# A change to a kernel

A Trainium2 kernel in Tile. Each change is traced through the code before it is run; then its result is given, and at the end why.

## The inputs

From the reference program:

~~~python
D_MODEL = 1024
BATCH = 1
SEQ = 512
DEPTH = 1
CHUNK = 64
MIX_WIDTH = D_MODEL
CONV_W = MIX_WIDTH // 2
LRU_W = MIX_WIDTH - CONV_W
N_CONV_HEADS = 8
N_LRU_HEADS = 8
CONV_HD = CONV_W // N_CONV_HEADS
LRU_HD = LRU_W // N_LRU_HEADS
SHORT_CONV_K = 3
LRU_CONV_K = 4
LRU_C = 8.0
N_IN = 3 * CONV_W + 2 * LRU_W
PEER_HEADS = 8
PEER_TOPK = 16
N_KEYS = 128
N_EXPERTS = N_KEYS * N_KEYS
PEER_DK = 128
PEER_DK_HALF = PEER_DK // 2
PEER_BLOCK = 128
EPS = 1e-6
MIX_WIDTH_2 = D_MODEL
MOBA_WIDTH = MIX_WIDTH_2 // 2
MOBA_HEAD_DIM = 64
MOBA_HEADS = MOBA_WIDTH // MOBA_HEAD_DIM
MOBA_BLOCK = 256
MOBA_TOPK = 3
QUERY_CHUNK = 128
GDN_WIDTH = MIX_WIDTH_2 - MOBA_WIDTH
GDN_HEAD_DIM = 128
GDN_HEADS = GDN_WIDTH // GDN_HEAD_DIM
GDN_CONV = 4
GDN_CHUNK = 64
IN_SPLITS = (MOBA_WIDTH,) * 4 + (GDN_WIDTH,) * 4 + (GDN_HEADS, GDN_HEADS)
IN_WIDTH = sum(IN_SPLITS)
RMS_EPS = 1e-6
NEG_INF = -1e30
_drawn_inputs = setup_inputs
def setup_inputs(seed=0):
    out = dict(first_inputs(seed))
    for name, value in second_inputs(seed + 1).items():
        if name != "x":
            out[name + "_2"] = value
    return out
def setup_inputs(seed=0):
    import zlib
    import numpy as np
    out = dict(_drawn_inputs(seed))
    spreads = {}
    factors = {'norm1_g': 3.989, 'b_r': 8.0, 'b_i': 8.0, 'gn_a': 7.615, 'gn_b': 7.588, 'norm2_g': 5.241}
    for name, (base, spread) in spreads.items():
        noise = np.random.default_rng([zlib.crc32(name.encode()), seed]).standard_normal(out[name].shape)
        drawn = base * np.exp(spread * noise) if base else spread * noise
        out[name] = __import__('jax').numpy.asarray(drawn.astype(out[name].dtype))
    for name, factor in factors.items():
        out[name] = (out[name] * factor).astype(out[name].dtype)
    return out
~~~

## The kernel

This version passes the check below. Parts that the changes do not touch are left out, as marked.

~~~python
import math
from contextlib import ExitStack
import numpy as np
import concourse.bass as bass
import concourse.tile as tile
from concourse import mybir
F32 = mybir.dt.float32
F32R = mybir.dt.float32r
F16 = mybir.dt.float16
I32 = mybir.dt.int32
U32 = mybir.dt.uint32
AF = mybir.ActivationFunctionType
OP = mybir.AluOpType
AX = mybir.AxisListType
PSUM = bass.MemoryType.PSUM
DRAM = bass.MemoryType.DRAM
P = 128
T = 512
D = 1024
KC = 8
NK = 128
HP = 8
TK = 16
TD = 384
GT = 32
NG = TD // GT
GN = 4
NF = 16
LAG = 50
HELD = 3
OG = 8
WRAW = 2
GRATE = 2.8
GRATE2 = 1.3
EPS = 1e-6
BIG = 1e30
GSCALE = 2.0 ** 14
_COLS = {}
# ... lines 39 to 46 left out
NCOLS = _n
_CA = {}
# ... lines 49 to 52 left out
NCA = _n
_CB = {}
# ... lines 55 to 58 left out
NCB = _n
def _shape_constants():
    p = np.arange(P)
    ca = np.zeros((P, NCA), np.float32)
    ca[:, slice(*_CA["ident"])] = np.eye(P)
    ca[:, slice(*_CA["ones"])] = 1.0
    ca[:, slice(*_CA["iota"])] = p[None, :]
    ca[:, _CA["misc"][0]] = EPS
    ca[:, _CA["misc"][0] + 1] = 1.0
# ... lines 68 to 70 left out
    low = p[:, None] >= p[None, :]
    cb[:, slice(*_CB["mnegT"])] = np.where(low.T, 0.0, -BIG)
    cb[:, slice(*_CB["tri"])] = low.T
    k = np.arange(-384, 128)
    rel = (k[None, :] - p[:, None]).astype(np.float32)
    cb[:, slice(*_CB["alibi"])] = np.where(rel <= 0, rel, -BIG)
    for n in range(7):
        b = 1 << n
# ... lines 79 to 85 left out
def _split(k, src, H, L):
    nc = k.nc
    copy = nc.scalar.activation(out=H, in_=src, func=AF.Copy)
    nc.vector.tensor_tensor(out=L, in0=src, in1=H.bitcast(F32), op=OP.subtract)
    return copy
def _mm3(k, ps, lH, lL, rH, rL, start, stop):
    nc = k.nc
    nc.tensor.matmul(out=ps, lhsT=lH, rhs=rH, start=start, stop=False)
    nc.tensor.matmul(out=ps, lhsT=lH, rhs=rL, start=False, stop=False)
    return nc.tensor.matmul(out=ps, lhsT=lL, rhs=rH, start=False, stop=stop)
OHB = 2
PLAN = [(18, 8), (18, 56), (12, 32)]
ORDER = [20, 16, 24, 21, 17, 25, 22, 18, 26, 23, 19, 27, 0, 4, 8, 12, 1, 5, 9, 13, 2, 6, 10, 14, 3, 7, 11, 15, 28, 29, 30, 31]
class _Weights:
    def __init__(self, k, srcs):
        self.k, self.srcs, self.raw, self.parts = k, srcs, [], []
    def get(self):
        k = self.k
        while self.srcs and len(self.raw) < 2:
            self.load()
        while self.raw and len(self.parts) < 2:
            self.split()
        return self.parts.pop(0)
    def first(self):
        self.load()
        self.split()
    def load(self):
        k = self.k
        t = k.wp.tile([P, KC, P], F32, name="wraw", tag="wraw", bufs=WRAW)
        k.nc.sync.dma_start(out=t, in_=self.srcs.pop(0))
        self.raw.append(t)
    def split(self):
        k = self.k
        H = k.wp.tile([P, KC, P], F32R, name="wH", tag="wH", bufs=2)
        L = k.wp.tile([P, KC, P], F32R, name="wL", tag="wL", bufs=2)
        self.last = _split(k, self.raw.pop(0), H, L)
        if self.srcs:
            self.load()
        self.parts.append((H, L))
def _token_sums(k, pps, groups, tag, bufs):
    nc = k.nc
    ps = pps.tile([P, T], F32, name="ps_ts", tag=tag, bufs=bufs)
    for i, sq in enumerate(groups):
        for tb in range(4):
            for m, q in enumerate(sq):
                nc.tensor.matmul(out=ps[:, i * 4 + tb:i * 4 + tb + 1], lhsT=q[:, tb * P:(tb + 1) * P],
                                 rhs=k.ones[:, 0:1], start=m == 0, stop=m == len(sq) - 1)
    return ps[:, 0:4 * len(groups)]
def _rstd(k, out, src, scale):
    k.nc.scalar.activation(out=out, in_=src, func=AF.Sqrt, scale=scale, bias=k.eps)
    k.nc.vector.reciprocal(out=out, in_=out)
def _row_of(k, pool, pps, vals, tag, bufs):
    nc = k.nc
    dg = pool.tile([P, 4, P], F32, name="dg", tag="dg", bufs=2)
    nc.vector.tensor_tensor(out=dg, in0=k.ident.rearrange("p (o n) -> p o n", o=1).broadcast_to([P, 4, P]),
                            in1=vals.rearrange("p (b o) -> p b o", o=1).broadcast_to([P, 4, P]), op=OP.mult)
    ps = pps.tile([P, T], F32, name="ps_row", tag=tag, bufs=bufs)
    nc.tensor.matmul(out=ps, lhsT=k.ones, rhs=dg.rearrange("p a b -> p (a b)"), start=True, stop=True)
    return ps
def _row_by_transposes(k, pps, block, tag, bufs):
    ps = pps.tile([P, 4, P], F32, name="ps_row", tag=tag, bufs=bufs)
    for tb in range(4):
        k.row_end = k.nc.tensor.transpose(ps[:, tb, :], block(tb), k.ident)
    return ps.rearrange("p a b -> p (a b)")
def _log1p_of_exp(k, pool, e, n, name):
    nc = k.nc
    z = pool.tile([P, n], F32, name=name + "_z", bufs=1)
    z2 = pool.tile([P, n], F32, name=name + "_z2", bufs=1)
    p = pool.tile([P, n], F32, name=name + "_p", bufs=1)
# ... lines 155 to 164 left out
def _softplus(k, pool, x, n, name):
    return _softplus_of(k, pool, x, _exp_of_minus_abs(k, pool, x, n, name), n, name)
def _exp_of_minus_abs(k, pool, x, n, name):
    a = pool.tile([P, n], F32, name=name + "_a", bufs=1)
    k.nc.scalar.activation(out=a, in_=x, func=AF.Abs)
    k.nc.scalar.activation(out=a, in_=a, func=AF.Exp, scale=-1.0)
    return a
def _softplus_of(k, pool, x, a, n, name):
    p = _log1p_of_exp(k, pool, a, n, name)
    k.nc.vector.scalar_tensor_tensor(out=p, in0=x, scalar=0.0, in1=p, op0=OP.max, op1=OP.add)
    return p
def _modulation_column(k, w, cb, n):
    o = k.ada[:, n:n + 1]
    k.nc.vector.scalar_tensor_tensor(out=w, in0=w, scalar=1.0, in1=cb, op0=OP.mult, op1=OP.mult, accum_out=o)
    return o
def _phase1(k):
    nc, tc, I = k.nc, k.tc, k.I
    with tc.tile_pool(name="p1", bufs=1, reuse_waits="tile") as p1, \
         tc.tile_pool(name="ps1", bufs=1, space=PSUM, reuse_waits="tile") as pps:
        def tile_(name, tag, bufs, shape=(P, T), dt=F32):
            return p1.tile(list(shape), dt, name=name, tag=tag, bufs=bufs)
        def bank(tag, bufs, shape=(P, T)):
            return pps.tile(list(shape), F32, name="ps_" + tag, tag=tag, bufs=bufs)
        c1 = p1.tile([1, D], F32, name="c1")
        nc.sync.dma_start(out=c1, in_=I["c"].rearrange("(o d) -> o d", o=1))
        xT = p1.tile([P, KC, T], F32, name="xT")
# ... lines 191 to 193 left out
        root = p1.tile([P, 1], F32, name="root")
# ... lines 195 to 197 left out
        cb = p1.tile([P, D], F32, name="cb")
        for h in range(2):
            ps = bank("gp", 2)
            nc.tensor.matmul(out=ps, lhsT=k.ones[0:1, :], rhs=c1[:, h * T:(h + 1) * T], start=True, stop=True)
            nc.scalar.activation(out=cb[:, h * T:(h + 1) * T], in_=ps, func=AF.Copy)
        warm = bank("gp", 2)
        def keep_busy(n):
            for i in range(n):
                nc.tensor.matmul(out=warm[:, 0:3 * P], lhsT=k.ones, rhs=k.busy, start=True, stop=True)
        keep_busy(3)
        def ada(s, dc):
            w = tile_("wada", "wada", 3, (P, D))
            nc.sync.dma_start(out=w, in_=I["wada"][s * 8 + dc])
            return _modulation_column(k, w, cb, s * 8 + dc)
        def ada_group(s, after):
            with tc.issue_after(after.ins):
                for dc in range(KC):
                    ada(s, dc)
            o = k.ada[:, s * 8:s * 8 + 8]
            nc.vector.tensor_tensor(out=o, in0=o, in1=k.col("b_ada", s * 8, 8), op=OP.add)
            return o
        sqs = []
        def add_square(dc, last):
            sq = tile_("sq8", ("th", "gc")[dc // 4], 4)
            nc.scalar.activation(out=sq, in_=xT[:, dc, :], func=AF.Square)
            sqs.append(sq)
            if 0 < dc <= last:
                return nc.vector.tensor_tensor(out=sqs[0], in0=sqs[0], in1=sq, op=OP.add)
        def rms_row(last):
            r = tile_("rms", "rms", 2, (P, 4))
            sums = _token_sums(k, pps, [[q] for q in sqs[0:1] + sqs[last + 1:]], "np", 2)
            if last < KC - 1:
                nc.vector.tensor_copy(out=r, in_=sums[:, 4:8])
                nc.vector.tensor_tensor(out=r, in0=r, in1=sums[:, 0:4], op=OP.add)
                sums = r
            _rstd(k, r, sums, 1.0 / D)
            sqs.clear()
            return _row_by_transposes(k, pps, lambda tb: r[:, tb:tb + 1].broadcast_to([P, P]), "np", 2)
        for dc in range(KC):
            added = add_square(dc, KC - 1)
        G1 = p1.tile([P, 8], F32, name="G1")
        nc.vector.scalar_tensor_tensor(out=G1, in0=k.col("b_ada", 8, 8), scalar=1.0, in1=k.col("norm1_g"),
                                       op0=OP.add, op1=OP.mult)
        row = tile_("rrow", "rrow", 1)
# ... lines 242 to 245 left out
        with tc.issue_after(k.row_end.ins):
            keep_busy(2)
        nc.scalar.activation(out=row, in_=rps, func=AF.Copy)
        hH, hL = k.new_hid()
        A1 = p1.tile([P, 8], F32, name="A1")
        first = [bank(*b) for b in (("zp", 4),) * 4 + (("np", 2), ("gp", 2)) * 2]
        for dc in range(KC):
# ... lines 253 to 255 left out
            A = A1[:, dc:dc + 1]
# ... lines 257 to 274 left out
            with tc.issue_after(scaled.ins):
                H, L = k.weights.get()
# ... lines 277 to 283 left out
        wri = p1.tile([P, 2, 4, P], F32, name="wri")
        nc.sync.dma_start(out=wri, in_=I["wri"])
        def zchunk(m):
            H, L = k.weights.get()
            ps = bank("zp", 4)
            for kc in range(KC):
                _mm3(k, ps, H[:, kc, :], L[:, kc, :], hH[:, kc, :], hL[:, kc, :], kc == 0, kc == KC - 1)
            return ps
        def conv(o, src, n, w, j, bias):
            wc = lambda i: k.col(w, i * 4 + j, 1)
            if bias is not None:
                nc.scalar.activation(out=o, in_=src, func=AF.Identity, scale=wc(n), bias=bias)
            else:
                nc.scalar.activation(out=o, in_=src, func=AF.Copy, scale=wc(n))
            for i in range(n - 1, -1, -1):
                z = n - i
                k.conv_end = nc.vector.scalar_tensor_tensor(out=o[:, z:T], in0=src[:, 0:T - z], scalar=wc(i),
                                                            in1=o[:, z:T], op0=OP.mult, op1=OP.add)
            return o
        xr = first[0:4]
        xc, rr, ii, tt, aa, gc = [], [], [], [], [], []
        for j in range(4):
            with tc.issue_after(k.conv_end.ins) if j else ExitStack():
                xc.append(conv(tile_("xc", "xc", 4), xr[j], 3, "conv_b", j, k.col("conv_b_b", j, 1)))
            gc.append(tile_("gcv", "gc", 4))
            nc.scalar.activation(out=gc[j], in_=first[4 + j], func=AF.Copy)
        with tc.issue_after(k.conv_end.ins):
            kc_ = _softplus_of(k, p1, k.neglam, ke, 4, "lru_k")
        nc.vector.tensor_scalar(out=kc_, in0=kc_, scalar1=8.0, scalar2=None, op0=OP.mult)
        nkc = p1.tile([P, 4], F32, name="nkc")
        nc.vector.tensor_scalar(out=nkc, in0=kc_, scalar1=-1.0, scalar2=None, op0=OP.mult)
        conv_b_end = k.conv_end
        for j in range(4):
            for g, lst, b in ((0, rr, "b_r"), (1, ii, "b_i")):
                ps = bank(("gp", "np")[g], 2)
                nc.tensor.matmul(out=ps, lhsT=wri[:, g, j, :], rhs=xc[j], start=True, stop=True)
                o = tile_("gate", "gate%d" % g, 4)
                gate = nc.scalar.activation(out=o, in_=ps, func=AF.Sigmoid, bias=k.col(b, j, 1))
# ... lines 322 to 347 left out
        def headnorm(ys, gname, m0):
            ps = bank("np", 2, (P, 4, 4, 2))
            ys = list(ys())
            for j, y in enumerate(ys):
                sq = tile_("sq", "sq", 2)
                nc.scalar.activation(out=sq, in_=y, func=AF.Square)
                for tb in range(4):
                    nc.tensor.matmul(out=ps[:, j, tb, :], lhsT=sq[:, tb * P:(tb + 1) * P], rhs=heads2,
                                     start=True, stop=True)
            r = tile_("hnr", "hnr", 2, (P, 4, 4, 2))
            _rstd(k, r, ps, 1.0 / 64)
            for j, y in enumerate(ys):
                rb = tile_("rb", "rb", 2, (P, 4, 2, 64))
                nc.scalar.activation(out=rb, func=AF.Copy,
                                     in_=r[:, j].rearrange("p b (n o) -> p b n o", o=1).broadcast_to([P, 4, 2, 64]))
                row = _row_by_transposes(k, pps, lambda tb: rb[:, tb].rearrange("p n o -> p (n o)"), "gp", 2)
# ... lines 364 to 366 left out
        def branch_b():
            for j in range(4):
                ps = zchunk(16 + j)
                g = tile_("gg", "gg", 4)
                with tc.issue_after(gate.ins):
                    nc.scalar.activation(out=g, in_=ps, func=AF.Gelu_apprx_tanh)
                nc.vector.tensor_tensor(out=hs[j], in0=hs[j], in1=g, op=OP.mult)
                yield hs[j]
        def branch_a():
            for j in range(4):
                ps = zchunk(j)
                nc.vector.tensor_tensor(out=cv[j], in0=cv[j], in1=ps, op=OP.mult)
                yield cv[j]
# ... lines 380 to 382 left out
        A2 = p1.tile([P, 8], F32, name="A2")
        nc.vector.scalar_tensor_tensor(out=A2, in0=sc2, scalar=1.0, in1=k.col("norm2_g"), op0=OP.add, op1=OP.mult)
        xa = []
        for m in range(KC):
            if m % 4 == 0:
                wo = [bank("zp", 4) for j in range(4)]
                for n in range(4):
                    H, L = k.weights.get()
# ... lines 391 to 397 left out
                                           op0=OP.mult, op1=OP.add)
            nc.sync.dma_start(out=k.x1d[m], in_=xT[:, m, :])
            add_square(m, KC - 2)
            xa.append(tile_("xa", ("gate0", "gate1")[m // 4], 4))
            nc.scalar.activation(out=xa[m], in_=xT[:, m, :], func=AF.Copy, scale=A2[:, m:m + 1])
        row = rms_row(KC - 2)
        k.h2H, k.h2L = k.new_hid()
        parts = []
        for dc in range(KC):
            t, sh = xa[dc], sh2[:, dc:dc + 1]
            H = k.h2H[:, dc, :]
            with tc.issue_after(parts[dc - 2].ins) if dc > 1 else ExitStack():
                nc.vector.tensor_tensor(out=t, in0=t, in1=row, op=OP.mult)
            nc.scalar.activation(out=H, in_=t, func=AF.Identity, bias=sh)
            parts.append(nc.vector.scalar_tensor_tensor(out=k.h2L[:, dc, :], in0=t, scalar=sh, in1=H.bitcast(F32),
                                                        op0=OP.add, op1=OP.subtract))
def _top16(k, pool, src, n, vals, idx):
    nc = k.nc
    work = pool.tile([P, NK], F32, name="work", tag="work", bufs=2)[:, 0:n]
    nc.vector.max(out=vals[:, 0:8], in_=src)
    nc.vector.match_replace(out=work, in_to_replace=vals[:, 0:8], in_values=src, imm_value=-3.0e38)
    nc.vector.max_index(out=idx[:, 0:8], in_max=vals[:, 0:8], in_values=src)
    nc.vector.max(out=vals[:, 8:16], in_=work)
    nc.vector.max_index(out=idx[:, 8:16], in_max=vals[:, 8:16], in_values=work)
def _lookup(k, pool, sel, table, out):
    nc = k.nc
    eq = pool.tile([P, TK, P], F16, name="eq", tag="eq", bufs=1)
    for s in range(TK):
        nc.vector.tensor_scalar(out=eq[:, s, :], in0=sel, scalar1=float(s), scalar2=None, op0=OP.is_equal)
    nc.vector.tensor_tensor(out=eq.rearrange("p s (r h) -> p s r h", h=HP),
                            in0=eq.rearrange("p s (r h) -> p s r h", h=HP),
                            in1=table.rearrange("p s (o h) -> p s o h", o=1).broadcast_to([P, TK, TK, HP]), op=OP.mult)
    for n in (8, 4, 2):
        nc.vector.tensor_tensor(out=eq[:, 0:n, :], in0=eq[:, 0:n, :], in1=eq[:, n:2 * n, :], op=OP.add)
    nc.vector.tensor_tensor(out=out, in0=eq[:, 0, :], in1=eq[:, 1, :], op=OP.add)
def _route(k, pool, ts, ti, i1, i2, g):
    nc = k.nc
    cand = pool.tile([P, HP, 112], F32, name="cand", tag="eq", bufs=1)
    s0 = ts[:, :, 0, :].rearrange("p h (a o) -> p h a o", o=1)
    s1 = ts[:, :, 1, :].rearrange("p h (o b) -> p h o b", o=1)
    nc.vector.tensor_tensor(out=cand[:, :, 0:64].rearrange("p h (a b) -> p h a b", b=16),
                            in0=s0[:, :, 0:4, :].broadcast_to([P, HP, 4, 16]),
                            in1=s1.broadcast_to([P, HP, 4, 16]), op=OP.add)
    nc.vector.tensor_tensor(out=cand[:, :, 64:112].rearrange("p h (a b) -> p h a b", b=4),
                            in0=s0[:, :, 4:16, :].broadcast_to([P, HP, 12, 4]),
                            in1=s1[:, :, :, 0:4].broadcast_to([P, HP, 12, 4]), op=OP.add)
    best = pool.tile([P, HP, TK], F32, name="best", tag="best", bufs=1)
    pos = pool.tile([P, HP, TK], U32, name="pos", tag="pos", bufs=1)
    for h in range(HP):
        _top16(k, pool, cand[:, h, :], 112, best[:, h, :], pos[:, h, :])
    def small(name, dt=F32):
        return pool.tile([P, HP, TK], dt, name=name, tag=name, bufs=1)
    posf, ge = small("posf"), small("ge")
    nc.vector.tensor_copy(out=posf, in_=pos)
    nc.vector.tensor_scalar(out=ge, in0=posf, scalar1=64.0, scalar2=None, op0=OP.is_ge)
    fl = []
    for name, op, arg in (("sh4", OP.logical_shift_right, 4), ("sh2", OP.logical_shift_right, 2),
                          ("an15", OP.bitwise_and, 15), ("an3", OP.bitwise_and, 3)):
        u = small("dec_u", U32)
        nc.vector.tensor_scalar(out=u, in0=pos, scalar1=arg, scalar2=None, op0=op)
        f = small(name)
        nc.vector.tensor_copy(out=f, in_=u)
        fl.append(f)
    kh = lambda t: t.rearrange("p (r h) -> p h r", h=HP)
    sel = []
    for a, b, off, name in ((fl[0], fl[1], -12.0, "sel1"), (fl[2], fl[3], 0.0, "sel2")):
        nc.vector.scalar_tensor_tensor(out=b, in0=b, scalar=off, in1=a, op0=OP.add, op1=OP.subtract)
        nc.vector.tensor_tensor(out=b, in0=b, in1=ge, op=OP.mult)
        o = pool.tile([P, P], F16, name=name, tag=name, bufs=1)
        nc.vector.tensor_tensor(out=kh(o), in0=a, in1=b, op=OP.add)
        sel.append(o)
    for c, out in ((0, i1), (1, i2)):
        tab = pool.tile([P, TK, HP], F16, name="tab", tag="tab", bufs=1)
        nc.vector.tensor_copy(out=tab.rearrange("p s h -> p h s"), in_=ti[:, :, c, :])
        _lookup(k, pool, sel[c], tab, out)
    top = best[:, :, 0:1].broadcast_to([P, HP, TK])
    e, sm = small("e"), pool.tile([P, HP], F32, name="esum", tag="esum", bufs=1)
    nc.vector.tensor_tensor(out=e, in0=best, in1=top, op=OP.subtract)
    nc.scalar.activation(out=e, in_=e, func=AF.Exp)
    nc.vector.tensor_reduce(out=sm, in_=e, axis=AX.X, op=OP.add)
    nc.vector.reciprocal(out=sm, in_=sm)
    nc.vector.tensor_tensor(out=kh(g), in0=e, in1=sm.rearrange("p (h o) -> p h o", o=1).broadcast_to([P, HP, TK]),
                            op=OP.mult)
def _peer(k, psum):
    nc, tc, I = k.nc, k.tc, k.I
    sb = ExitStack()
    pa = sb.enter_context(tc.tile_pool(name="pa", bufs=1, reuse_waits="tile"))
    rctx = ExitStack()
    pr = rctx.enter_context(tc.tile_pool(name="pr", bufs=1, side="right", reuse_waits="tile"))
    psS = psum.enter_context(tc.tile_pool(name="psS", bufs=2, space=PSUM, reuse_waits="tile"))
    k.psS = psS
    ring = {}
    gd = [k.dr.tile([NG, P, n, GT], F32, name="gd%d" % n) for n in (NF, NK - NF)]
    h2H, h2L = k.h2H, k.h2L
    sc0 = k.dr.tile([HP, P, 2 * NK], F32, name="sc0")
    ts = [pr.tile([P, HP, 2, TK], F32, name="ts0")]
    ti = [pr.tile([P, HP, 2, TK], U32, name="ti0")]
    def s_chunk(c, after=None):
        H, L = k.weights.get()
        ps = psS.tile([P, TD], F32, name="psS", tag="S")
        for kc in range(KC):
            with tc.issue_after(after.ins) if after and kc == 0 else ExitStack():
                _mm3(k, ps, H[:, kc, :], L[:, kc, :], h2H[:, kc, P:T], h2L[:, kc, P:T], kc == 0, kc == KC - 1)
        r = pa.tile([P, TD], F32, name="ring", tag="ring", bufs=LAG)
        nc.scalar.activation(out=r, in_=ps, func=AF.Gelu)
        ring[c] = r
    def topk(b, h, sc):
        for c in range(2):
            _top16(k, pr, sc[:, c * NK:(c + 1) * NK], NK, ts[b][:, h, c, :], ti[b][:, h, c, :])
    def routed(b):
        i1 = pr.tile([P, P], F32, name="i1", tag="i1", bufs=1)
        i2 = pr.tile([P, P], F32, name="i2", tag="i2", bufs=1)
        g = pr.tile([P, P], F32, name="g", tag="g", bufs=1)
        _route(k, pr, ts[b], ti[b], i1, i2, g)
        return i1, i2, g
    with ExitStack() as bctx:
        pb = bctx.enter_context(tc.tile_pool(name="pb", bufs=1, reuse_waits="tile"))
        psX = bctx.enter_context(tc.tile_pool(name="psX", bufs=6, space=PSUM, reuse_waits="tile"))
        iota = pb.tile([P, NK], F16, name="iota")
        nc.vector.tensor_copy(out=iota, in_=k.iota)
        for b in (1, 2, 3):
            ts.append(pb.tile([P, HP, 2, TK], F32, name="ts%d" % b))
            ti.append(pb.tile([P, HP, 2, TK], U32, name="ti%d" % b))
        def scores(h, q, sk):
            for b in (1, 2, 3, 0):
                ps = psX.tile([P, T], F32, name="ps_sc", tag="x")
                nc.tensor.matmul(out=ps[:, :2 * NK], lhsT=q[:, b * P:(b + 1) * P], rhs=sk,
                                 start=True, stop=True)
                s = pq.tile([P, 2 * NK], F32, name="sc", tag="sc", bufs=3)
                nc.scalar.activation(out=s, in_=ps[:, :2 * NK], func=AF.Copy)
                if b == 0:
                    nc.sync.dma_start(out=sc0[h], in_=s)
                else:
                    topk(b, h, s)
        qctx = ExitStack()
        pq = qctx.enter_context(tc.tile_pool(name="pq", bufs=1, reuse_waits="tile"))
        last = None
        W = [k.weights.get() for h in range(2)]
        qs = [psX.tile([P, T], F32, name="ps_q", tag="x") for h in range(2)]
        for kc in range(KC):
            for (H, L), ps in zip(W, qs):
                _mm3(k, ps, H[:, kc, :], L[:, kc, :], h2H[:, kc, :], h2L[:, kc, :], kc == 0, kc == KC - 1)
        for h in range(HP):
            if h < 2:
                ps = qs[h]
            else:
                H, L = k.weights.get()
                ps = psX.tile([P, T], F32, name="ps_q", tag="x")
                for kc in range(KC):
                    _mm3(k, ps, H[:, kc, :], L[:, kc, :], h2H[:, kc, :], h2L[:, kc, :], kc == 0, kc == KC - 1)
            sk = pq.tile([P, 2 * NK], F32, name="sk", tag="sk", bufs=2)
            nc.sync.dma_start(out=sk, in_=I["sk"][:, h, :])
            q = pq.tile([P, T], F32, name="q", tag="q", bufs=2)
            nc.scalar.activation(out=q, in_=ps, func=AF.Copy)
            if last:
                scores(*last)
            last = h, q, sk
        scores(*last)
        qctx.close()
        po = bctx.enter_context(tc.tile_pool(name="po", bufs=1, reuse_waits="tile"))
        def twice(t):
            return t.rearrange("p (c o) -> p c o", o=1).broadcast_to([P, t.shape[1], 2])
        def route(b):
            ps = psX.tile([P, T], F32, name="ps_t", tag="x")
            for n, t in enumerate(routed(b)):
                nc.tensor.transpose(ps[:, n * P:(n + 1) * P], t, k.ident)
            iT = po.tile([P, 2 * P, 2], F16, name="iT", tag="iT", bufs=2)
            nc.scalar.activation(out=iT, in_=twice(ps[:, 0:2 * P]), func=AF.Copy)
            gs = po.tile([P, P], F32, name="gs", tag="gs", bufs=2)
            nc.vector.tensor_scalar(out=gs, in0=ps[:, 2 * P:3 * P], scalar1=GSCALE, scalar2=None, op0=OP.mult)
            gHL = po.tile([P, 2 * P, 2], F16, name="gHL", tag="gHL", bufs=2)
            nc.vector.tensor_copy(out=gHL[:, 0:P, :], in_=twice(gs))
            nc.vector.tensor_tensor(out=gs, in0=gs, in1=gHL[:, 0:P, 0], op=OP.subtract)
            nc.vector.tensor_copy(out=gHL[:, P:, :], in_=twice(gs))
            return iT, gHL, gs
        def spread(b, iT, gHL, gL):
            def onehots(o, in0, vals, op):
                return nc.vector.tensor_tensor(
                    out=o.rearrange("p t (x o) -> p t x o", o=2), in0=in0, op=op,
                    in1=vals.rearrange("p t (x o) -> p t x o", x=1).broadcast_to([P, o.shape[1], NK // 2, 2]))
            io = iota.rearrange("p (t x o) -> p t x o", t=1, o=2).broadcast_to([P, OG, NK // 2, 2])
            for gq in range(P // GT):
                st = po.tile([P, NK, GT], F32, name="st", tag="st", bufs=2)
                for to in range(0, GT, OG):
                    t0 = gq * GT + to
                    A, E, B0, B1 = (po.tile([P, OG, NK], F16, name=n, tag=n, bufs=OHB if n != "ohE" else 1)
                                    for n in ("ohA", "ohE", "ohB0", "ohB1"))
                    onehots(A, io, iT[:, t0:t0 + OG, :], OP.is_equal)
                    onehots(E, io, iT[:, P + t0:P + t0 + OG, :], OP.is_equal)
                    Ev = E.rearrange("p t (x o) -> p t x o", o=2)
                    last = onehots(B0, Ev, gHL[:, t0:t0 + OG, :], OP.mult)
                    onehots(B1[:, 0:OG // 2, :], Ev[:, 0:OG // 2], gHL[:, P + t0:P + t0 + OG // 2, :], OP.mult)
                    for j in range(OG // 2, OG):
                        nc.scalar.activation(out=B1[:, j, :], in_=E[:, j, :], func=AF.Copy, scale=gL[:, t0 + j:t0 + j + 1])
                    k.after_spread = last
                    for j0 in range(0, OG, 4):
                        ps = psX.tile([P, 4, NK], F32, name="ps_g", tag="x")
                        for j in range(4):
                            for n, B in enumerate((B0, B1)):
                                k.spread_end = nc.tensor.matmul(out=ps[:, j, :], lhsT=A[:, j0 + j, :],
                                                                rhs=B[:, j0 + j, :], start=n == 0, stop=n == 1)
                        o = to + j0
                        nc.scalar.activation(out=st[:, :, o:o + 4], in_=ps.rearrange("p t n -> p n t"),
                                             func=AF.Copy, scale=1.0 / GSCALE)
                for part, cs in zip(gd, (slice(0, NF), slice(NF, NK))):
                    nc.scalar.dma_start(out=part[(b - 1) * (P // GT) + gq], in_=st[:, cs, :])
        r1 = route(1)
        r2 = route(2)
        spread(1, *r1)
        r3 = route(3)
        spread(2, *r2)
        spread(3, *r3)
        for c in range(LAG):
            s_chunk(c, k.spread_end if c >= LAG - HELD else None)
    pc = sb.enter_context(tc.tile_pool(name="pc", bufs=1, reuse_waits="tile"))
    psV = psum.enter_context(tc.tile_pool(name="psV", bufs=1, space=PSUM, reuse_waits="tile"))
    pv = [[psV.tile([P, 512], F32, name="pv%d%d" % (b, h)) for h in range(2)] for b in range(3)]
    uidx = pc.tile([P, P], I32, name="uidx")
    vidx = pc.tile([P, P], I32, name="vidx")
    act0 = pc.tile([P, P], F32, name="act0")
    h2tok = pc.tile([P, D], F32, name="h2tok")
    g0 = pc.tile([P, P], F32, name="g0")
    def tokens_of_block0():
        f = pc.tile([P, KC, P], F32, name="h2f", tag="vraw", bufs=3)
        nc.vector.tensor_tensor(out=f, in0=h2H[:, :, 0:P].bitcast(F32), in1=h2L[:, :, 0:P].bitcast(F32), op=OP.add)
        for hf in range(2):
            ps = psS.tile([P, 4, P], F32, name="ps_h", tag="S")
            for j in range(4):
                nc.tensor.transpose(ps[:, j, :], f[:, hf * 4 + j, :], k.ident)
            nc.scalar.activation(out=h2tok[:, hf * 512:(hf + 1) * 512], in_=ps.rearrange("p a b -> p (a b)"),
                                 func=AF.Copy)
    def gather_route():
        i1, i2, g = routed(0)
        for a, b, o in ((i1, i2, uidx), (i2, i1, vidx)):
            f = pc.tile([P, P], F32, name="fidx", tag="fidx", bufs=1)
            nc.vector.scalar_tensor_tensor(out=f, in0=a, scalar=float(NK), in1=b, op0=OP.mult, op1=OP.add)
            nc.vector.tensor_copy(out=o, in_=f)
        nc.vector.tensor_copy(out=g0, in_=g)
    def gather(n):
        row = k.px.tile([P, D], F32, name="row", tag="row", bufs=4)
        if n < P:
            nc.gpsimd.indirect_dma_start(out=row, out_offset=None, in_=I["uN"],
                                         in_offset=bass.IndirectOffsetOnAxis(ap=uidx[:, n:n + 1], axis=0))
            nc.vector.scalar_tensor_tensor(out=row, in0=row, scalar=1.0, in1=h2tok, op0=OP.mult, op1=OP.mult,
                                           accum_out=act0[:, n:n + 1])
            if n == P - 1:
                nc.scalar.activation(out=act0, in_=act0, func=AF.Gelu)
                nc.vector.tensor_tensor(out=act0, in0=act0, in1=g0, op=OP.mult)
            return
        n -= P
        nc.gpsimd.indirect_dma_start(out=row, out_offset=None, in_=k.vrows,
                                     in_offset=bass.IndirectOffsetOnAxis(ap=vidx[:, n:n + 1], axis=0))
        if n == 0:
            k.acc0 = k.px.tile([P, D], F32, name="acc0")
            nc.vector.tensor_scalar(out=k.acc0, in0=row, scalar1=act0[:, 0:1], scalar2=None, op0=OP.mult)
# ... lines 653 to 655 left out
    def row_tile(name):
        return k.px.tile([P, D], F32, name=name, tag="row", bufs=4)
    gn, n5, due = 0, 0, 0.0
    g4 = None
    for c in range(NK):
        if c % GN == 0:
            g4 = pc.tile([P, NG, GN, GT], F32, name="g4", tag="g4", bufs=2)
            src, c0 = (gd[0], c) if c < NF else (gd[1], c - NF)
            nc.sync.dma_start(out=g4, in_=src[:, :, c0:c0 + GN, :].rearrange("g p n t -> p g n t"))
        vraw = pc.tile([P, D], F32, name="vraw", tag="vraw", bufs=3)
        nc.sync.dma_start(out=vraw, in_=I["vR"][c])
        vH = pc.tile([P, D], F32R, name="vH", tag="vH", bufs=2)
        vL = pc.tile([P, D], F32R, name="vL", tag="vL", bufs=2)
# ... lines 669 to 672 left out
        cH = pc.tile([P, TD], F32R, name="cH", tag="cH", bufs=2)
        cL = pc.tile([P, TD], F32R, name="cL", tag="cL", bufs=2)
        _split(k, r, cH, cL)
        for b in range(3):
            bs = slice(b * P, (b + 1) * P)
            first, last = c == 0, c == NK - 1
            for h in range(2):
                nc.tensor.matmul(out=pv[b][h], lhsT=cH[:, bs], rhs=vH[:, h * 512:(h + 1) * 512],
# ... lines 681 to 684 left out
            for h in range(2):
                nc.tensor.matmul(out=pv[b][h], lhsT=cL[:, bs], rhs=vH[:, h * 512:(h + 1) * 512],
                                 start=False, stop=last)
        if c + LAG < NK:
            s_chunk(c + LAG)
        if c < 4:
            with tc.issue_after(k.after_spread.ins):
                for h in (2 * c, 2 * c + 1):
                    s = pr.tile([P, 2 * NK], F32, name="s0", tag="s0", bufs=2)
                    nc.sync.dma_start(out=s, in_=sc0[h])
                    topk(0, h, s)
        elif c == 4:
# ... lines 697 to 699 left out
            k.px = k.ctx.enter_context(tc.tile_pool(name="px", bufs=1, side="right", reuse_waits="tile"))
        else:
            due += GRATE if c + LAG < NK else GRATE2
            while gn < min(2 * P, due if c < NK - 5 else 2 * P):
                gather(gn)
                gn += 1
# ... lines 706 to 717 left out
    for i in range(4):
        o = k.px.tile([P, 2, T], F32, name="x2T", tag="row", bufs=4)
# ... lines 720 to 723 left out
def _mixer2(k, psum, pv):
    nc, tc, I = k.nc, k.tc, k.I
    ctx, c4 = ExitStack(), ExitStack()
    p4 = c4.enter_context(tc.tile_pool(name="p4", bufs=1, reuse_waits="tile"))
    def tile_(name, tag, bufs, shape=(P, T), dt=F32):
        return p4.tile(list(shape), dt, name=name, tag=tag, bufs=bufs)
    def small(name, n=16):
        return p4.tile([P, n], F32, name=name)
# ... lines 732 to 736 left out
    for b in range(3):
        tok.append([])
        for h in range(2):
            o = tile_("ptok", *(("kT", 4), ("kT", 4), ("vT", 2))[b])
            if h == 0:
                nc.scalar.activation(out=o, in_=pv[b][h], func=AF.Copy)
            else:
                nc.vector.tensor_copy(out=o, in_=pv[b][h])
            tok[-1].append(o)
    cb = p4.tile([P, NCB], F32, name="cb4")
    nc.sync.dma_start(out=cb, in_=I["cb"])
    C = {n: cb[:, slice(*v)] for n, v in _CB.items()}
    wt = p4.tile([P, KC, 8], F32, name="wt")
    nc.sync.dma_start(out=wt, in_=I["wtail"])
    wtH = p4.tile([P, KC, 8], F32R, name="wtH")
    wtL = p4.tile([P, KC, 8], F32R, name="wtL")
    _split(k, wt, wtH, wtL)
    psum.close()
    pps = ctx.enter_context(tc.tile_pool(name="ps4", bufs=1, space=PSUM, reuse_waits="tile"))
    def bank(name, tag, shape=(P, T)):
        return pps.tile(list(shape), F32, name="ps_" + name, tag=tag, bufs={"pp": 2, "ps": 3, "pa": 2, "po": 1}[tag])
    def rstd(out, src, scale):
        _rstd(k, out, src, scale)
    def row_of(vals):
        return _row_by_transposes(k, pps, lambda tb: vals[:, tb:tb + 1].broadcast_to([P, P]), "ps", 3)
    def row_sb(vals, name):
        ps = row_of(vals)
        o = p4.tile([P, T], F32, name=name)
        nc.scalar.activation(out=o, in_=ps, func=AF.Copy)
        return o
    fp = small("fp", 8)
# ... lines 768 to 772 left out
    for dc in range(KC):
        ps = bank("pt", "pa", (P, 4, P))
# ... lines 775 to 777 left out
        nc.vector.scalar_tensor_tensor(out=x, in0=ps.rearrange("p a b -> p (a b)"),
                                       scalar=g2[:, dc:dc + 1], in1=x, op0=OP.mult, op1=OP.add)
        nc.scalar.activation(out=hH[:, dc, :], in_=x, func=AF.Copy, scale=fp[:, dc:dc + 1])
        nc.vector.scalar_tensor_tensor(out=hL[:, dc, :], in0=x, scalar=fp[:, dc:dc + 1],
                                       in1=hH[:, dc, :].bitcast(F32), op0=OP.mult, op1=OP.subtract)
        for n, (eng, scale) in enumerate(((nc.vector, 1.0), (nc.vector, fg[:, dc:dc + 1]))):
            sq = tile_("sq", ("AM", "P1")[n], 2)
            nc.scalar.activation(out=sq, in_=x, func=AF.Square, scale=scale)
# ... lines 786 to 790 left out
        for (H, L), ps in zip(first, kq):
            _mm3(k, ps, H[:, dc, :], L[:, dc, :], hH[:, dc, :], hL[:, dc, :], dc == 0, dc == KC - 1)
    sums = _token_sums(k, pps, [[acc[0]], [acc[1]]], "ps", 3)
# ... lines 794 to 800 left out
    def proj(m, tag="pp"):
        H, L = k.weights.get()
        ps = bank("p", tag)
        for kc in range(KC):
            _mm3(k, ps, H[:, kc, :], L[:, kc, :], hH[:, kc, :], hL[:, kc, :], kc == 0, kc == KC - 1)
        return ps
    ps = bank("gates", "pa")
    for kc in range(KC):
        _mm3(k, ps[0:8, :], wtH[:, kc, :], wtL[:, kc, :], hH[:, kc, :], hL[:, kc, :], kc == 0, kc == KC - 1)
    gt = tile_("gt", "tmp", 3)
    nc.scalar.activation(out=gt[0:8, :], in_=ps[0:8, :], func=AF.Copy)
    kq.append(proj(24, "pa"))
    ps = bank("gatesT", "ps", (P, 4, 8))
    for tb in range(4):
        nc.tensor.matmul(out=ps[:, tb, :], lhsT=gt[0:8, tb * P:(tb + 1) * P], rhs=k.ident[0:8, 0:8],
                         start=True, stop=True)
    gates = p4.tile([P, 4, 8], F32, name="gates")
    nc.vector.tensor_tensor(out=gates, in0=ps, in1=r2.rearrange("p (b o) -> p b o", o=1).broadcast_to([P, 4, 8]),
# ... lines 819 to 827 left out
    ps = bank("gc", "ps", (P, 32))
    nc.tensor.matmul(out=ps[:, 0:16], lhsT=C["tri"], rhs=gg, start=True, stop=True)
    nc.tensor.matmul(out=ps[:, 16:32], lhsT=k.ones, rhs=gg, start=True, stop=True)
    nc.vector.tensor_copy(out=gcum, in_=ps[:, 0:16])
    nc.vector.tensor_tensor(out=glast, in0=ps[:, 16:32], in1=gcum, op=OP.subtract)
    nc.scalar.activation(out=egc, in_=gcum, func=AF.Exp)
    nc.scalar.activation(out=kds, in_=glast, func=AF.Exp)
    def qkv(m, n, tag, bufs):
        ps = kq.pop(0) if kq else proj(m)
        xp = tile_("xp", "xp", 2, (P, 3 + T))
        nc.vector.memset(xp[:, 0:3], 0.0)
        nc.vector.tensor_tensor(out=xp[:, 3:], in0=ps, in1=row2, op=OP.mult)
        o = tile_(tag, tag, bufs)
        wc = lambda i: k.col("conv2", i * 12 + n, 1)
        nc.scalar.activation(out=o, in_=xp[:, 3:3 + T], func=AF.Copy, scale=wc(3))
        for i in (2, 1, 0):
            nc.vector.scalar_tensor_tensor(out=o, in0=xp[:, i:i + T], scalar=wc(i), in1=o, op0=OP.mult, op1=OP.add)
        nc.scalar.activation(out=o, in_=o, func=AF.Silu)
        return o
    for tb in range(4):
        for hf in range(2):
# ... lines 849 to 851 left out
            o = tile_("x3", "pT", 3)
            nc.scalar.activation(out=o, in_=ps.rearrange("p a b -> p (a b)"), func=AF.Copy, scale=r1[:, tb:tb + 1])
            nc.sync.dma_start(out=k.x3d[tb, :, hf * T:(hf + 1) * T], in_=o)
    u_all = p4.tile([P, 4, 4, P], F32, name="u_all")
    glc = p4.tile([P, 4, 4], F32, name="glc")
# ... lines 857 to 860 left out
    def mm4(lhsT, rhs):
        ps = pps.tile([P, 4, P], F32, name="ps_inv", tag="ps", bufs=3)
        for tb in range(4):
            nc.tensor.matmul(out=ps[:, tb, :], lhsT=lhsT[:, tb, :], rhs=rhs[:, tb, :],
                             start=True, stop=True)
        return ps
    def tokmajor(src, tag="ps"):
        ps = bank("tm", tag, (P, 4, P))
        for tb in range(4):
            nc.tensor.transpose(ps[:, tb, :], src[:, tb * P:(tb + 1) * P], k.ident)
        return ps
    def gram(a, b):
        ps = pps.tile([P, 4, P], F32, name="ps_gr", tag="ps", bufs=3)
        for tb in range(4):
            bs = slice(tb * P, (tb + 1) * P)
            nc.tensor.matmul(out=ps[:, tb, :], lhsT=a[:, bs], rhs=b[:, bs], start=True, stop=True)
        return ps
    def delta_inputs(h, ins):
# ... lines 879 to 890 left out
        rkq = p4.tile([P, 8], F32, name="rkq", tag="rkq", bufs=2)
# ... lines 892 to 894 left out
        sc = p4.tile([P, 3, 4], F32, name="ksc", tag="ksc", bufs=2)
# ... lines 896 to 901 left out
    def delta_head(h, kT, q, vT, rk, rq, brk, bek, kdk):
        def bc(t):
            return t.rearrange("p (b o) -> p b o", o=1).broadcast_to([P, 4, P])
        row = row_of(hcols(gcum, h))
# ... lines 906 to 918 left out
        AT = tile_("AT", "AT", 2, (P, 4, P))
# ... lines 920 to 922 left out
        X = tile_("X", "X", 2, (P, 4, P))
        XT = tile_("XT", "XT", 2, (P, 4, P))
        for n in range(7):
            AM = tile_("AM", "AM", 2, (P, 4, P))
# ... lines 927 to 934 left out
            P1 = tile_("P1", "P1", 2, (P, 4, P))
            nc.scalar.activation(out=P1, in_=ps, func=AF.Copy)
            yield
            if n < 6:
                nc.vector.tensor_tensor(out=X, in0=X, in1=mm4(XT, P1), op=OP.subtract)
                nc.scalar.activation(out=XT, in_=tokmajor(flat(X)), func=AF.Copy)
            else:
                nc.vector.tensor_tensor(out=XT, in0=XT, in1=mm4(P1, XT), op=OP.subtract)
# ... lines 943 to 945 left out
        ik = k.px.tile([P, 2, 4, P], F32, name="ik", tag="row", bufs=4)
# ... lines 947 to 951 left out
        ps = tokmajor(kT)
        kv = k.px.tile([P, 2, 4, P], F32, name="kv", tag="acc0", bufs=1)
# ... lines 954 to 959 left out
        ps = tokmajor(vT)
        nc.vector.tensor_tensor(out=vb, in0=ps, in1=bc(hcols(beta, h)), op=OP.mult)
        nc.scalar.activation(out=u_all[:, :, h, :], in_=mm4(XT, vb), func=AF.Copy)
        w = tile_("nwT", "nwT", 4, (P, 4, P))
        nc.scalar.activation(out=w, in_=mm4(kbe, XT), func=AF.Copy, scale=-1.0)
        nwT.append(flat(w))
    azs, yv = [], []
    def recurrence():
        S = tile_("S", "AM", 2, (P, 4, P))
        nc.vector.memset(S, 0.0)
        for tb in range(4):
            cs = slice(tb * P, (tb + 1) * P)
            ps = pps.tile([P, 4, P], F32, name="ps_w", tag="ps", bufs=3)
            for h in range(4):
                nc.tensor.matmul(out=ps[:, h, :], lhsT=nwT[h][:, cs], rhs=S[:, h, :], start=True, stop=True)
            yield
            vn = tile_("vn", "P1", 2, (P, 4, P))
            nc.vector.tensor_tensor(out=vn, in0=u_all[:, tb, :, :], in1=ps, op=OP.add)
            if tb < 3:
                ps = pps.tile([P, 4, P], F32, name="ps_s", tag="ps", bufs=3)
                S2 = tile_("S", "AM", 2, (P, 4, P))
                for h in range(4):
                    nc.tensor.matmul(out=ps[:, h, :], lhsT=kdec[h][:, tb, :], rhs=vn[:, h, :], start=True, stop=True)
                for h in range(4):
                    nc.vector.scalar_tensor_tensor(out=S2[:, h, :], in0=S[:, h, :], scalar=glc[:, h, tb:tb + 1],
# ... lines 985 to 987 left out
            for h in range(4):
                nc.tensor.matmul(out=po[:, h, :], lhsT=qT[h][:, cs], rhs=S[:, h, :], start=True, stop=False)
                nc.tensor.matmul(out=po[:, h, :], lhsT=inT[h][:, tb, :], rhs=vn[:, h, :], start=False, stop=True)
            o = u_all[:, tb, :, :]
            nc.scalar.activation(out=o, in_=po, func=AF.Copy)
            sq = tile_("sq", "tmp", 3, (P, 4, P))
            nc.scalar.activation(out=sq, in_=o, func=AF.Square)
            ss = p4.tile([P, 4], F32, name="ss", tag="ss", bufs=2)
# ... lines 996 to 999 left out
            S = S2
            yield
    def projections(j, st):
# ... lines 1003 to 1010 left out
        av = tile_("av", "av", 2, (P, 4, P))
        nc.scalar.activation(out=av, in_=tokmajor(vT, "pa"), func=AF.Copy)
        yield
        az = tile_("az", "az", 4)
# ... lines 1015 to 1017 left out
        yield
    halves = [slice(0, 64), slice(64, 128)]
    def softmax(j, st):
        aq, ak, av, az, pr = st[j]
        for qb in range(4):
            nk = (qb + 1) * P
            pss = []
            for rows in halves:
                ps = pps.tile([P, T], F32, name="ps_l", tag="pa", bufs=2)
                nc.tensor.matmul(out=ps[:, 0:nk], lhsT=aq[rows, qb * P:(qb + 1) * P], rhs=ak[rows, 0:nk],
                                 start=True, stop=True)
                pss.append(ps)
            for hh, ps in enumerate(pss):
# ... lines 1031 to 1034 left out
                mx = p4.tile([P, 2], F32, name="mx", tag="mx", bufs=10)
# ... lines 1036 to 1042 left out
    def values(j, st):
        aq, ak, av, az, pr = st[j]
        po = pps.tile([P, T], F32, name="ps_ao", tag="po", bufs=1)
        for kb in range(4):
            nq = (4 - kb) * P
            pts = []
            for hh in range(2):
                ps = pps.tile([P, T], F32, name="ps_pT", tag="pa", bufs=2)
# ... lines 1051 to 1056 left out
                else:
                    nc.scalar.activation(out=pT[:, 0:nq], in_=ps[:, 0:nq], func=AF.Copy)
                pts.append(pT)
            yield
            for rows, pT in zip(halves, pts):
                nc.tensor.matmul(out=po[rows, kb * P:T], lhsT=av[:, kb, rows], rhs=pT[:, 0:nq],
                                 start=kb == 0, stop=kb == 3)
            yield
# ... lines 1065 to 1091 left out
    def gates_of_delta():
        for h in range(4):
            z = tile_("dz", ("X", "XT")[h // 2], 2)
            nc.vector.tensor_tensor(out=z, in0=proj(28 + h), in1=row2, op=OP.mult)
            nc.scalar.activation(out=z, in_=z, func=AF.Silu)
            zs.append(z)
            yield
    yd = []
    def gated_norm():
        for h in range(4):
            ps = bank("oT", "ps", (P, 4, P))
            for tb in range(4):
                nc.tensor.transpose(ps[:, tb, :], u_all[:, tb, h, :], k.ident)
            z = zs[h]
            nc.vector.scalar_tensor_tensor(out=z, in0=flat(ps), scalar=k.col("gdn_norm"), in1=z,
                                           op0=OP.mult, op1=OP.mult)
            yd.append(z)
            yield
    def chain(*gens):
        for g in gens:
            yield from g
    def heads(ins):
        gens = [delta_head(*i) for i in ins]
        while gens:
            gens = [g for g in gens if next(g, gens) is not gens]
            yield
    def weave(a, na, b, nb):
        done = 0
        for i in range(na):
            next(a, None)
            while (done + 1) * na <= (i + 1) * nb:
                next(b, None)
                done += 1
# ... lines 1125 to 1128 left out
    A = chain(heads(ins[0]), heads(ins[1]), recurrence())
    B = chain(delta_inputs(2, ins[1]), delta_inputs(3, ins[1]), attention())
# ... lines 1131 to 1135 left out
    yH, yL = k.new_hid()
    for m, y in enumerate(azs + yd):
        _split(k, y, yH[:, m, :], yL[:, m, :])
        yv.append((yH[:, m, :], yL[:, m, :]))
    c4.close()
    p5 = ctx.enter_context(tc.tile_pool(name="p5", bufs=1, reuse_waits="tile"))
    def home(name, shape=(P, D), dt=F32):
        return p5.tile(list(shape), dt, name=name)
    def load(t, src):
        nc.sync.dma_start(out=t, in_=src)
        return t
# ... lines 1147 to 1163 left out
    def products(hf, tb, rq, H, L):
        bs = slice(tb * P, (tb + 1) * P)
        for n in range(2):
            yH, yL = yv[2 * rq + n]
            _mm3(k, acc[hf][tb], yH[:, bs], yL[:, bs], H[:, n, :], L[:, n, :], rq == 0 and n == 0, rq == 3 and n == 1)
    def leave(hf, tb):
        ps = acc[hf][tb]
        nc.scalar.activation(out=sqs[tb % 2], in_=ps, func=AF.Square, accum_out=ss[:, tb, hf:hf + 1])
        cs = slice(hf * T, (hf + 1) * T)
        nc.vector.tensor_tensor(out=mixed[tb][:, cs], in0=ps, in1=post[:, cs], op=OP.mult)
    halves2 = lambda t: t.rearrange("p (k c) -> p k c", c=T)
    for rq in range(4):
        H, L = (halves2(t.rearrange("p a b -> p (a b)")) for t in k.weights.get())
# ... lines 1177 to 1184 left out
    for tb in range(4):
        for rq, (H, L, raw) in enumerate(late):
            products(1, tb, rq, halves2(H), halves2(L))
        leave(1, tb)
# ... lines 1189 to 1191 left out
        for hf in range(2):
            cs = slice(hf * T, (hf + 1) * T)
            o = mixed[tb][:, cs]
            nc.vector.scalar_tensor_tensor(out=o, in0=o, scalar=r, in1=x3[tb][:, cs], op0=OP.mult, op1=OP.add)
            nc.sync.dma_start(out=k.O["out"][tb * P:(tb + 1) * P, cs], in_=o)
    ctx.close()
def build(nc, tc, I, O, upto=9):
    k = _K()
    k.nc, k.tc, k.I, k.O, k.upto = nc, tc, I, O, upto
    with ExitStack() as ctx:
        k.ctx = ctx
        cp = ctx.enter_context(tc.tile_pool(name="const", bufs=1))
        k.wp = ctx.enter_context(tc.tile_pool(name="wp", bufs=1))
        hid = ctx.enter_context(tc.tile_pool(name="hid", bufs=1, side="right"))
        dr = ctx.enter_context(tc.tile_pool(name="dr", bufs=1, space=DRAM))
        k.dr = dr
        k.x3d = dr.tile([4, P, D], F32, name="x3d")
        k.x1d = dr.tile([KC, P, T], F32, name="x1d")
        k.cd = dr.tile([1, D], F32, name="cd")
        ca = cp.tile([P, NCA], F32, name="ca")
        nc.sync.dma_start(out=ca, in_=I["ca"])
        cols = cp.tile([P, NCOLS], F32, name="cols")
        nc.sync.dma_start(out=cols, in_=I["cols"])
        k.vrows = I["vR"].rearrange("a b d -> (a b) d")
        k.ada = cp.tile([P, 48], F32, name="ada")
        k.ident = ca[:, slice(*_CA["ident"])]
        k.ones = ca[:, slice(*_CA["ones"])]
        k.iota = ca[:, slice(*_CA["iota"])]
        k.busy = ca[:, 0:3 * P]
        k.eps = ca[:, _CA["misc"][0]:_CA["misc"][0] + 1]
        k.one = ca[:, _CA["misc"][0] + 1:_CA["misc"][0] + 2]
        k.heads2 = ca[:, _CA["misc"][0] + 2:_CA["misc"][0] + 4]
        def col(name, i=0, n=None):
            a, b = _COLS[name]
            return cols[:, a + i:(b if n is None else a + i + n)]
        k.col = col
        k.neglam = cp.tile([P, 4], F32, name="neglam")
        nc.vector.tensor_scalar(out=k.neglam, in0=col("lam"), scalar1=-1.0, scalar2=None, op0=OP.mult)
        def new_hid():
            return (hid.tile([P, KC, T], F32R, name="hidH", tag="hidH"),
                    hid.tile([P, KC, T], F32R, name="hidL", tag="hidL"))
        k.new_hid = new_hid
        k.weights = _Weights(k, [I["w_in0"][kc] for kc in range(KC)] + [I["w_in"][m] for m in range(12)]
                             + [I["w_out"][m] for m in range(KC)] + [I["w_q"][h] for h in range(HP)]
                             + [I["uT"][c] for c in range(NK)] + [I["w_in2"][m] for m in ORDER]
                             + [I["w_out2"][m] for m in range(4)])
        _phase1(k)
# ... lines 1239 to 1247 left out
def layout(inp):
# ... lines 1249 to 1251 left out
    tiles = lambda w: f(w.reshape(KC, P, -1, P).transpose(2, 1, 0, 3))
# ... lines 1253 to 1269 left out
    z["wri"] = wri
    sk = np.zeros((P, HP, 2 * NK), np.float32)
    for c in range(2):
        sk[c * 64:c * 64 + 64, :, c * NK:(c + 1) * NK] = a["sub_keys"][0, :, c].transpose(2, 0, 1)
    z["sk"] = sk
    eu = a["expert_u"][0]
    ev = a["expert_v"][0]
    z["uN"] = eu
    z["uT"] = f(eu.reshape(NK, NK, KC, P).transpose(1, 3, 2, 0))
    z["vR"] = f(ev.reshape(NK, NK, D).transpose(1, 0, 2))
    cols = np.zeros((P, NCOLS), np.float32)
    def put(name, v):
        cols[:, slice(*_COLS[name])] = v
    put("b_ada", colv(a["b_ada"][0]))
    for n, s in (("norm1_g", "norm1_g"), ("norm2_g", "norm2_g"), ("pre", "norm_pre_w_2"),
# ... lines 1285 to 1300 left out
_INS = ("xT", "c", "wada", "w_in0", "w_in", "w_out", "w_q", "w_in2", "wtail", "w_out2", "wri", "sk", "uN", "uT", "vR",
        "cols", "ca", "cb", "final_g", "post")
def kernel(**inputs):
    import concourse.bacc as bacc
    from concourse.bass_utils import run_bass_kernel_spmd
    z = layout(inputs)
    nc = bacc.Bacc("TRN2", target_bir_lowering=False, num_devices=1)
    I = {n: nc.dram_tensor(n, z[n].shape, mybir.dt.from_np(z[n].dtype), kind="ExternalInput").ap() for n in _INS}
    O = {"out": nc.dram_tensor("out", (T, D), F32, kind="ExternalOutput").ap()}
    with tile.TileContext(nc, schedule_with_timeline_sim=True) as tc:
        build(nc, tc, I, O)
    r = run_bass_kernel_spmd(nc, [z], core_ids=[0])
    return r.results[0]["out"][None]
~~~

## The check

Each version is built for the chip and then run in the instruction-level simulator with its race detector on. The run must end, and the outputs must be finite and agree with the reference within bounds. A version can fail by a data race, a semaphore race, a deadlock, NaN or inf, wrong values, a read of memory that it has not written, or a refusal by the build. The simulator fills memory that was never written with NaN and refuses most reads of bytes that still belong to an earlier tile. Tile gives a tile its slot at its first write; tiles of one tag take their slots in the order in which the code first writes them, while other ready work may be reordered; a deadlock over slots is found when the kernel is built.

## Change 1, to the kernel above

~~~diff
--- before.py
+++ after.py
@@ -520,11 +520,14 @@
             ti.append(pb.tile([P, HP, 2, TK], U32, name="ti%d" % b))
         def scores(h, q, sk):
             for b in (1, 2, 3, 0):
-                ps = psX.tile([P, T], F32, name="ps_sc", tag="x")
-                nc.tensor.matmul(out=ps[:, :2 * NK], lhsT=q[:, b * P:(b + 1) * P], rhs=sk,
-                                 start=True, stop=True)
                 s = pq.tile([P, 2 * NK], F32, name="sc", tag="sc", bufs=3)
-                nc.scalar.activation(out=s, in_=ps[:, :2 * NK], func=AF.Copy)
+                pair = [psX.tile([P, T], F32, name="ps_sc", tag="x") for i in range(2)]
+                for i, ps in enumerate(pair):
+                    rows = slice(i * 64, (i + 1) * 64)
+                    nc.tensor.matmul(out=ps[:, :NK], lhsT=q[rows, b * P:(b + 1) * P],
+                                     rhs=sk[rows, i * NK:(i + 1) * NK], start=True, stop=True)
+                for i, ps in enumerate(pair):
+                    nc.scalar.activation(out=s[:, i * NK:(i + 1) * NK], in_=ps[:, :NK], func=AF.Copy)
                 if b == 0:
                     nc.sync.dma_start(out=sc0[h], in_=s)
                 else:
~~~

### Trace

1. The diff has one hunk, in `scores`. It removes one PSUM tile `ps_sc` (tag "x", pool psX, bufs=6) per block b, with a K=128 matmul of N=256 into `ps[:, :2 * NK]` and one copy to `s`. It adds a list `pair` of two tiles of tag "x", two matmuls with K=64 on partitions 0-63 and 64-127 of `q` and `sk`, each N=128 into columns 0-127 of its own tile, and two ScalarE copies into the halves of `s`. The `s` tile call moves ahead of the PSUM tiles.

2. Do the values agree? `layout` fills `sk[c * 64:c * 64 + 64, :, c * NK:(c + 1) * NK]` in an array made by `np.zeros`, so sk is block diagonal: rows 0-63 hold columns 0-127, rows 64-127 hold columns 128-255. The old product for column n < 128 sums over 128 rows, of which rows 64-127 contribute zeros. The new i=0 uses rows 0-63 and columns 0:128; i=1 uses rows 64-127 and columns 128:256. Only products with exact zeros are dropped. The halves land in `s[:, 0:128]` and `s[:, 128:256]`, the layout `topk` slices by `c * NK` and `sc0[h]` stores. The values agree.

3. Are the operands legal? lhsT is `q[rows, b*128:(b+1)*128]`, [64, 128] float32; rhs is `sk[rows, ...]`, [64, 128] float32. Both start at partition 0 or 64, the same for each pair. The Trainium skill's TensorE page takes the row tile from the operands' start partition at 0/32/64/96 and the column tile from the output's; the output has 128 partitions from 0. Output is 128 fp32, 512 bytes, inside one 2 KiB bank. The kernel's own `softmax` forms the same shape of operand with `aq[rows, ...]` over `halves`. The build has nothing to refuse.

4. Do the two row tiles collide in PSUM? The matmuls i=0 and i=1 sit in row groups 0-63 and 64-127 and may run concurrently. The PSUM page warns that two TensorE writes from different row tiles into one bank × quadrant collide, and Tile gives two TensorE instructions in one tensor queue order only. Here each has its own tile `[P, T]` of 2048 bytes, a whole bank. While the two tiles are both live, they occupy distinct slots of six.

5. What about later reuse of a bank? With 8 "x" tiles per h, tile n goes to a slot freed by an older tile. Slot 0 might be used by pair b=1 i=0, and by a later i=1 three pairs on. The new write needs the old tile's release, which depends on the ScalarE copy that read it, and that copy waits for the old matmul. So two row tiles cannot be in flight in one bank. A `ps_q` tile from `_mm3`, full rows, is likewise read by a ScalarE copy into `q` before its slot returns.

6. Does the slot order deadlock? `qs` takes two slots first, then h=0 and h=1 read them through `nc.scalar.activation(out=q, in_=ps...)`. At h=1, q of h=1 is copied before `scores(*last)`. At h=2 the new `ps_q` is first written before scores(1). So at `scores` at most two slots are needed at once, and the matmuls of a pair precede their copies. Each tile waits only on copies of earlier tiles. Tile `s` is first written by the copy i=0, after both matmuls; three `sc` slots are freed by `topk` or the DMA, which depend on no later "x" tile. Order of first writes in tags "x" and "sc" has no cycle.

7. Is all of `s` written before being read? i=0 writes columns 0-127 and i=1 columns 128-255; `topk` c=0 reads the first half, c=1 the second, and the DMA reads all. Tile tracks these dependencies. In PSUM only `ps[:, :NK]` is read, which the matmul wrote with `start=True`; columns 128-511 are unread. The start flag clears bits only in that tile's own bank.

8. Space: psX still has 6 banks and psS 2, total 8; the change adds no pool. `sc` keeps its size and bufs. The late binding of `pq` in the closure is as before: `scores` runs after `pq` is assigned. The comprehension variable `i` and loop variable `ps` shadow nothing needed.

9. Weighing: no fault followed from any step. The riskiest new access is the pair of concurrent row-tiled matmuls; it is closed by `pair = [psX.tile([P, T], F32, ...) for i in range(2)]`, a separate bank for each. The forecast is a pass.

Verdict before the run: it passes the check (chance of passing: 93 in 100).

### Result

The version passed the check.

## Why change 1 passed

A near version failed with a data race:

~~~text
PsumBankConflict: PSUM bank conflict (core 0): PE WRITE(ps_sc_1703) and the earlier PE WRITE(ps_sc_1703) both use PSUM bank 6, partitions 0-31, and nothing orders them: the earlier instruction is PE instruction #820 and engine PE is only synchronized with PE instructions through #816. PSUM collision: two Tensor Engine matmuls from different row tiles (stationary operands at SBUF partitions 0 and 64, tiling mode 64x128) write the same PSUM bank quadrant (partitions 0-127 and 0-127) without ordering. The PE array runs different row tiles of one tiling mode concurrently; on trn2 this is NRT error 1004 (PSUM_COLLISION) at 4 or more fp32 columns per matmul and silently wrong sums at 1-2 columns.
[cut]
~~~

From that version to this one:

~~~diff
--- before.py
+++ after.py
@@ -521,11 +521,12 @@
         def scores(h, q, sk):
             for b in (1, 2, 3, 0):
-                ps = psX.tile([P, T], F32, name="ps_sc", tag="x")
-                for i in range(2):
+                s = pq.tile([P, 2 * NK], F32, name="sc", tag="sc", bufs=3)
+                pair = [psX.tile([P, T], F32, name="ps_sc", tag="x") for i in range(2)]
+                for i, ps in enumerate(pair):
                     rows = slice(i * 64, (i + 1) * 64)
-                    nc.tensor.matmul(out=ps[:, i * NK:(i + 1) * NK], lhsT=q[rows, b * P:(b + 1) * P],
+                    nc.tensor.matmul(out=ps[:, :NK], lhsT=q[rows, b * P:(b + 1) * P],
                                      rhs=sk[rows, i * NK:(i + 1) * NK], start=True, stop=True)
-                s = pq.tile([P, 2 * NK], F32, name="sc", tag="sc", bufs=3)
-                nc.scalar.activation(out=s, in_=ps[:, :2 * NK], func=AF.Copy)
+                for i, ps in enumerate(pair):
+                    nc.scalar.activation(out=s[:, i * NK:(i + 1) * NK], in_=ps[:, :NK], func=AF.Copy)
                 if b == 0:
                     nc.sync.dma_start(out=sc0[h], in_=s)
~~~

The easiest break is two TensorE writes from different row tiles into one PSUM bank. `q[rows, ...]` and `sk[rows, ...]` start at partitions 0 and 64, so the two matmuls of a block sit in different row groups and may run together.

The near version wrote both halves into one tile, `ps[:, i * NK:(i + 1) * NK]`. Its columns were disjoint, but the bank and quadrants were the same. The message reports two PE writes to `ps_sc_1703` in bank 6, with stationary operands at partitions 0 and 64 and nothing ordering them.

The rule comes from the message and from the Trainium skill's PSUM page: different row tiles may not access one bank at the same time, and software must prevent it.

Here `pair = [psX.tile([P, T], F32, ...) for i in range(2)]` makes two tiles of 2048 bytes, a bank each. While both tiles are live, they cannot share a slot. A later matmul in a reused bank waits for the ScalarE copy that read it, and that copy waited for the old matmul.

The values hold because `sk` is block diagonal: `np.zeros` filled only in `sk[c * 64:c * 64 + 64, :, c * NK:(c + 1) * NK]`. The old K=128 matmul used full rows, so it had no second row tile.

On a chip. No chip run of this version is shown, and a pass in the simulator leaves that open.

The trace in hindsight. The forecast was right. Step 4 decided it, naming the row-tile collision and the separate banks; step 5 closed reuse through the ScalarE copy.

Step 5 has one false count: "With 8 "x" tiles per h". `scores` takes 4 × 2 = 8, and `ps_q` adds one, so each h uses 9. The conclusion does not depend on it, since the release rule holds for any slot order.

The result settles, at the build and in the simulator, the doubts over slot deadlock, bank reuse and legality of K=64 operands at partition 64. The zero blocks of `sk` are in printed lines of `layout`; no deciding step rested on left-out code.

To carry over. When a matmul is split by contraction rows into operands starting at different SBUF partitions, check that each row tile writes its own PSUM tile, since disjoint columns of one bank do not separate them, and that bank reuse waits for the reader of the earlier result.
